# A change to a kernel

A Trainium2 kernel in Tile. Each change is traced through the code before it is run; then its result is given, and at the end why.

## The inputs

From the reference program:

~~~python
D_MODEL = 1024
BATCH = 1
SEQ = 512
DEPTH = 1
HEAD_DIM = 64
H_NSA = 4
H_DIL = 6
H_SB = 6
DIL_PAIRS = ((128, 1), (512, 4), (2048, 16))
N_DIL_GROUPS = len(DIL_PAIRS)
H_PER_DIL = H_DIL // N_DIL_GROUPS
CMP_LEN = 32
CMP_STRIDE = 16
CMP_HIDDEN = 128
SEL_BLOCK = 64
SEL_TOPK = 16
WIN_NSA = 512
Q_BLOCK = 128
D_FF = 4 * D_MODEL
N_SOFTMAX_HEADS = H_NSA + H_DIL
RMS_EPS = 1e-6
NEG_INF = -1e30
FORCE_BONUS = 1e4
NSA_Q_W = H_NSA * HEAD_DIM
NSA_KV_W = 6 * HEAD_DIM
NSA_GATE_W = 3 * H_NSA
DIL_W = 3 * H_DIL * HEAD_DIM
SB_W = 3 * H_SB * HEAD_DIM
D_PROJ = NSA_Q_W + NSA_KV_W + NSA_GATE_W + DIL_W + SB_W
PROJ_SPLITS = (NSA_Q_W, NSA_Q_W + NSA_KV_W, NSA_Q_W + NSA_KV_W + NSA_GATE_W,
               NSA_Q_W + NSA_KV_W + NSA_GATE_W + DIL_W)
D_CAT = (H_NSA + H_PER_DIL + H_SB) * HEAD_DIM
DEPTH_2 = 2
CHUNK = 64
N_MIXERS = 2
RWKV_HEAD = 64
RWKV_HEADS = D_MODEL // RWKV_HEAD
DECAY_LORA = 64
AAA_LORA = 64
MV_LORA = 32
GATE_LORA = 160
GN_EPS = 64e-5
CONV_WIDTH = 31
def setup_inputs(seed=0):
    out = dict(first_inputs(seed))
    for name, value in second_inputs(seed + 1).items():
        if name != "x":
            out[name + "_2"] = value
    return out
def setup_inputs(seed=0):
    import zlib
    import numpy as np
    out = dict(_drawn_inputs(seed))
    spreads = {}
    factors = {'norm_mix': 3.493,
     'qk_gain_nsa': 8.0,
     'qk_gain_dil': 8.0,
     'cmp_pe': 2.995,
     'mem_norm_g_2': 8.0,
     'norm_xattn_g_2': 8.0,
     'rwkv_w1_2': 3.434,
     'rwkv_w2_2': 3.43,
     'rwkv_ln_g_2': 3.316,
     'rwkv_ln_b_2': 8.0,
     'conv_b_in_2': 7.59,
     'conv_dw_b_2': 4.285,
     'conv_ln_g_2': 2.875,
     'conv_ln_b_2': 8.0,
     'conv_b_out_2': 5.16}
    for name, (base, spread) in spreads.items():
        noise = np.random.default_rng([zlib.crc32(name.encode()), seed]).standard_normal(out[name].shape)
        drawn = base * np.exp(spread * noise) if base else spread * noise
        out[name] = jnp.asarray(drawn.astype(out[name].dtype))
    for name, factor in factors.items():
        out[name] = (out[name] * factor).astype(out[name].dtype)
    return out
~~~

## The kernel

This version passes the check below. Parts that the changes do not touch are left out, as marked.

~~~python
import numpy as np
from contextlib import ExitStack, contextmanager
from itertools import zip_longest
import concourse.bacc as bacc
import concourse.bass as bass
import concourse.tile as tile
from concourse import mybir
from concourse.bass_utils import run_bass_kernel_spmd
F32 = mybir.dt.float32
F32R = mybir.dt.float32r
BF = mybir.dt.bfloat16
AF = mybir.ActivationFunctionType
ALU = mybir.AluOpType
AX = mybir.AxisListType
PSUM = bass.MemoryType.PSUM
P = 128
S = 512
D = 1024
KT = 8
# ... lines 20 to 22 left out
def pack(w, nb, kb=8):
    K, N = w.shape
    return w.reshape(K // (P * kb), kb, P, N // nb, nb).transpose(0, 3, 2, 1, 4).reshape(
        K // (P * kb), N // nb, P, kb * nb)
# ... lines 27 to 63 left out
def host(inp):
# ... lines 65 to 96 left out
    rows = np.concatenate([inp["w_out"][0][384:], inp["w_out"][0][:384]], 0)
# ... lines 98 to 125 left out
    a["conv_in"] = pack(w, 256)[0]
    a["conv_out"] = pack(b["conv_w_out"][0], 256)[0]
    r = {k[5:]: v[0] for k, v in b.items() if k.startswith("rwkv_") and v.shape[0]}
    for i in range(6):
        vec(f"mu{i}", fm(r["mu"][i]))
    for n in ("w0", "a0", "k_k", "k_a", "r_k", "ln_g", "ln_b"):
# ... lines 132 to 145 stand in the diff
    t = np.arange(S, dtype=np.float32)
    a["q_aug"] = np.stack([np.broadcast_to(heads[:, None], (10, S)), -heads[:, None] * t[None]])
    a["k_aug"] = np.stack([np.broadcast_to(t[None], (8, S)), np.ones((8, S), np.float32)])
    a["kc_aug"] = np.stack([16.0 * np.arange(32) + 31, np.ones(32)])
    a["c_f32"] = np.concatenate([consts()[k] for k in BF_CONSTS + R_CONSTS] + [
# ... lines 151 to 153 left out
class K:
    def __init__(self, ctx, tc, I, at):
        self.tc, self.nc, self.I, self.at = tc, tc.nc, I, at
        nc = self.nc
        e = lambda **k: ctx.enter_context(tc.tile_pool(**k))
        self.pool = lambda s, **k: s.enter_context(tc.tile_pool(reuse_waits="tile", **k))
        self.cp = e(name="cst", bufs=1)
        self.st = e(name="stat", bufs=1)
# ... lines 162 to 167 stand in the diff
        for i, (key, v) in enumerate(((1e-6, 1e-6), (64e-5, 64e-5), (1e-5, 1e-5), ("lnh", -np.log(2.0)),
                                      ("lnk", 14 * np.log(2.0)))):
            t = self.cp.tile([P, 1], F32, name=f"eps{i}")
            nc.vector.memset(t, float(v))
            self.epsc[key] = t
        nc.scalar.preload_act_table_set("natural_log_exp_and_others")
    def constants(self, pool, tags):
        nc, I = self.nc, self.I
# ... lines 176 to 195 left out
                    b = self.cp.tile([P, P], F32R, name="r_" + k)
# ... lines 197 to 201 left out
        b = self.cp.tile([P, P], BF, name="b_ident")
        nc.vector.tensor_copy(b, self.c["ident"])
        self.c["b_ident"] = b
    def tables(self, after):
        with self.tc.issue_after(after.ins):
            self.nc.scalar.preload_act_table_set("natural_log_exp_and_others")
    def v(self, name, i=0, rows=slice(0, P)):
        o, n = self.at[name]
        return self.vecs[rows, o + i:o + i + 1]
    def load_x(self):
        self.gain, self.xs = None, []
        self.xs_ = ExitStack()
        xp = self.pool(self.xs_, name="x", bufs=1, side="right")
# ... lines 215 to 217 left out
    def spill_x(self):
        d = self.tc.dram_tile([KT, P, S], F32, name="x_spill")
        for k in range(KT):
            self.nc.sync.dma_start(d[k], self.x[k])
        return d, self.xs_.close
    def psum(self, s, n, name="mm"):
        self.mm = self.pool(s, name=name, bufs=n, space=PSUM)
    def wpool(self, s, n=2, raw=2, side=None):
        self.wh = self.pool(s, name="wh", bufs=n, side=side)
        self.wr = self.pool(s, name="wr", bufs=raw, side=side)
    @contextmanager
    def queued(self, ins):
        with ExitStack() as s:
            for i in ins:
                s.enter_context(self.tc.issue_after(i.ins))
            yield
    def weights(self, src, n, lo_on=None, cut=1, before=None):
        nc = self.nc
        w = src.shape[-1]
        hi = self.wh.tile([P, w], F32R, name="whi")
        lo = self.wh.tile([P, w], F32R, name="wlo")
        for q in range(cut):
            if before:
# ... lines 241 to 251 stand in the diff
        lo = pool.tile(shape or [P, S], F32R, name=tag + "l", bufs=bufs)
        if gain is None:
            nc.scalar.copy(hi, src)
            nc.vector.tensor_tensor(lo, src, hi.bitcast(F32), op=ALU.subtract)
        else:
            nc.scalar.activation(hi, src, AF.Copy, scale=gain)
            nc.vector.scalar_tensor_tensor(lo, src, gain, hi.bitcast(F32), op0=ALU.mult, op1=ALU.subtract)
        return hi, lo
    def mm3(self, ps, wh, wl, xh, xl, start, stop):
        nc = self.nc
        nc.tensor.matmul(ps, wl, xh, start=start, stop=False)
        nc.tensor.matmul(ps, wh, xl, start=False, stop=False)
        nc.tensor.matmul(ps, wh, xh, start=False, stop=stop)
    def lin_fm(self, w, xs, m, n=P, order=None, nt=S, ps=None):
        if ps is None:
            ps = self.mm.tile([P, S], F32, name="ps")[:, :nt]
        wh, wl = w
        last = len(xs) - 1
        for k, (xh, xl) in enumerate(xs):
            kk = order[k] if order else k
            self.mm3(ps, wh[:, kk, m * P:m * P + n], wl[:, kk, m * P:m * P + n], xh, xl, k == 0, k == last)
        return ps
    def lin_outer(self, ws, xs, order=None):
        pss = [self.mm.tile([P, S], F32, name="ps") for _ in range(2 * len(ws))]
        last = len(xs) - 1
        for k, (xh, xl) in enumerate(xs):
            kk = order[k] if order else k
            for i, ps in enumerate(pss):
                wh, wl = ws[i // 2]
# ... lines 281 to 283 left out
    def lin_tm(self, w, xs, n, outer=False):
        wh, wl = w
        last = len(xs) - 1
        for tiles in [range(4)] if outer else [[i] for i in range(4)]:
            pss = [self.mm.tile([P, S], F32, name="ps")[:, :n] for _ in tiles]
# ... lines 289 to 292 left out
            yield from pss
    def rstd_from(self, pool, ps, tag, n=S, eps=1e-6, out=None, scale=1.0, bias="lnh", bufs=1):
        nc = self.nc
        tile = lambda nm: pool.tile([P, n], F32, name=tag + ("_t" if bufs == 2 else nm), bufs=bufs)
        t = tile("_t")
        nc.scalar.activation(t, ps, AF.Ln, scale=scale, bias=self.epsc[eps] if eps else 0.0)
# ... lines 299 to 305 stand in the diff
            nc.vector.tensor_tensor(t, ps, t, op=ALU.mult)
# ... lines 307 to 327 stand in the diff
        if self.gain != gain or len(self.xs) < KT:
            self.next_norm(gain)
            for i in range(KT):
# ... lines 331 to 338 stand in the diff
        nc = self.nc
        acc = None
        for k, x in enumerate(tiles):
            q = pool.tile([P, S], F32, name=tags[k > 0], bufs=2 if k else 1)
            nc.scalar.activation(q, x, AF.Square)
            if acc is None:
                acc = q
            else:
                (eng or nc.vector).tensor_tensor(acc, acc, q, op=ALU.add)
        return pool, acc, tags
    def rms_end(self, sums):
        pool, acc, tags = sums
        self.rstd = out = self.st.tile([P, S], F32, name="rms")
        ps = self.mm.tile([P, S], F32, name="ps")
        self.nc.tensor.matmul(ps, self.c["ones_d"], acc, start=True, stop=True)
        self.rstd_from(pool, ps, tags[1][:-2], out=out, bufs=2)
        return out
class Cut:
    def __init__(self, t):
        self.t, self.at, self.n = t, {}, 0
    def tile(self, shape, dt=F32, name=None, bufs=1):
        if name not in self.at:
# ... lines 361 to 366 stand in the diff
    e = k.pool
    sps = ExitStack()
    k.psum(sps, 7)
    yp = e(sy, name="fb_y", bufs=1)
    keep = e(st, name="fb_keep", bufs=1)
# ... lines 372 to 376 left out
    rcol = keep.tile([P, 8], F32, name="rcol")
    gcm = keep.tile([P, 4, 4], F32, name="gcm")
    gcv = gate.rearrange("p i (h b) -> p i h b", b=3)
# ... lines 380 to 386 left out
    mp = e(sm, name="fb_mem", bufs=1, side="right")
# ... lines 388 to 401 left out
                nc.tensor.matmul(z[:, :P], c["b_ident"], c["m_strict"], start=False, stop=True)
# ... lines 403 to 418 left out
                        nc.tensor.matmul(z[:, off:n], c["r_" + wt], gg, start=False, stop=False, skip_group_check=True)
                        nc.tensor.matmul(z[:, off:n], c["r_" + wt], ggh, start=False, stop=last, skip_group_check=True)
# ... lines 421 to 428 left out
    with ExitStack() as s1:
        xp = e(s1, name="fb_x", bufs=1)
        k.wh = e(s1, name="wh", bufs=2)
        tp = e(s1, name="fb_t", bufs=2)
        k.wr = e(s1, name="wr", bufs=2)
        xs, xt = [], sq + sk + stk
# ... lines 435 to 441 left out
        sums = k.rms_begin(xt, xp, eng=nc.gpsimd)
# ... lines 443 to 447 left out
        def qknorm(ps, gains, outs, scale=1.0):
            raw = xp.tile([P, S], F32, name="rms_t", bufs=2)
# ... lines 450 to 453 left out
                ms = k.mm.tile([P, S], F32, name="ps")
# ... lines 455 to 464 left out
        def token_major(b, w=None):
            n = 256 if b < 3 else 140
            m = min(n, 896 - b * 256)
            w = w or k.weights(k.I["w_in_tm"][b] if b < 3 else k.I["w_in_tl"], n, cut=2)
            for i, ps in enumerate(k.lin_tm(w, xs, n, outer=b == 0)):
                if b + i == 0:
                    k.rms_end(sums)
                    psc = k.mm.tile([P, S], F32, name="ps")
                    for j in range(4):
                        nc.tensor.transpose(psc[:, j * P:j * P + P], k.rstd[:, j * P:j * P + P], c["ident"])
                    nc.vector.tensor_copy(rcol[:, :4], psc.rearrange("p (i q) -> p i q", q=P)[:, :, 0])
                nc.scalar.activation(V[:, i, b * 256:b * 256 + m], ps[:, :m], AF.Copy, scale=rcol[:, i:i + 1])
                if b == 3:
                    nc.scalar.activation(gate[:, i], ps[:, 128:140], AF.Copy, scale=rcol[:, i:i + 1])
            if b == 3:
                k.tables(nc.scalar.activation(gate, gate, AF.Sigmoid))
        def feature_major(b, w=None):
# ... lines 482 to 507 left out
                    qknorm(ps, [k.v("gd1", 0, r) for r in hs], [ka[0:64, h], ka[0:64, h + 1]])
        def room(name):
            return yp.tile([P, S], F32R, name=name).bitcast(F32)
        def compress():
            cut = Cut(room("y2h"))
            for i in range(4):
                nc.vector.tensor_scalar(gcm[:, i], gcv[:, i, :, 0], c["has_cmp"][:, i:i + 1], None, op0=ALU.mult)
            w2 = room("y2l")[:, :128].rearrange("p (a b) -> p a b", b=64)
            nc.sync.dma_start(w2.rearrange("p a b -> p (a b)"), k.I["cmp_w2"])
            ps = op.tile([P, S], F32, name="o")
            for j in range(2):
                rhs = room("y0h").rearrange("p (l n) -> p l n", n=32)
                o0, _ = k.at[f"pe{j}"]
                src = bass.AP(tensor=stk[j].tensor, offset=stk[j].offset, ap=[list(stk[j].ap[0]), [2, 16], [16, 31]])
                nc.vector.tensor_tensor(rhs[:, :, :31], src,
                                        k.vecs[:, o0:o0 + 16].unsqueeze(2).to_broadcast([P, 16, 31]), op=ALU.add)
                for l in range(16):
                    if l % 4 == 0:
                        w1 = room(("y0l", "y1h", "y1l")[l // 4 % 3]).rearrange("p (b c) -> p b c", c=P)
# ... lines 527 to 529 left out
            hid = cut.tile([P, 64], name="hid").rearrange("p (j n) -> p j n", n=32)
# ... lines 531 to 538 left out
            nc.scalar.activation(ksq, ps[:64, :31], AF.Square)
            vc = cut.tile([31, 64], name="vc")
            nc.scalar.copy(vc, ps[:31, 64:128])
            ps = op.tile([P, S], F32, name="o")
            nc.tensor.matmul(ps[:, :31], c["blk64"][0:64, :], ksq, start=True, stop=True)
            y = k.rstd_from(cut, ps[:, :31], "ckn", 31)
            nc.vector.scalar_tensor_tensor(kc[0:64, :31], kraw, k.v("gn1", 0, hs[0]), y[0:64],
                                           op0=ALU.mult, op1=ALU.mult)
            yield
            ps = op.tile([P, S], F32, name="o")
            pv = ps.rearrange("p (h i n) -> p h i n", h=4, i=4)
            for h in range(4):
                for i in range(4):
                    nc.tensor.matmul(pv[:, h, i, :31], qa[:, h, i * P:i * P + P], kc[:, :31], start=True, stop=True)
# ... lines 553 to 569 left out
        feature_major(0, wf)
        sps.close()
        op = e(s0, name="fb_o", bufs=1, space=PSUM)
        sp = e(s0, name="fb_s", bufs=3, space=PSUM)
        k.psum(sps, 4)
        stick_breaking(0)
        token_major(1)
        feature_major(1)
# ... lines 578 to 595 stand in the diff
    ap = e(st, name="fb_a", bufs=2)
    def pair(srcs, dsts, o, vs, start, stop):
        for src, dst, copy in zip(srcs, dsts, (nc.scalar.copy, nc.vector.tensor_copy)):
            last = copy(dst, src)
        for h in range(2):
            i = nc.tensor.matmul(o[hs[h]], vs[h], dsts[h], start=start, stop=stop, skip_group_check=True)
            if h == 0:
                tc.add_manual_dep(i.ins, last.ins.name, mybir.DependencyInfo(
                    mybir.DependencyClass.Sync, mybir.DependencyReason.DATA), reason="both heads")
    def transpose_pv(probs, o, vsl, starts, stop):
        js = sorted({j for _, j in probs[0]}, reverse=True)
        for j in js:
            qs = [i for i in range(4) if (i, j) in probs[0]]
            lo, n = qs[0], len(qs)
# ... lines 610 to 639 left out
                    nc.tensor.matmul(z[:, n - P:n], c["b_ident"], c["m_causal"], start=False, stop=True)
# ... lines 641 to 667 left out
                    nc.tensor.matmul(z[:, b * P:b * P + P], c["b_ident"], c[mk[g][0 if b == nb - 1 else 1]],
                                     start=False, stop=(b == nb - 1))
# ... lines 670 to 689 left out
    k.wr = e(sm, name="wr", bufs=2, side="right")
    k.wh = e(sm, name="wh", bufs=2, side="right")
# ... lines 692 to 695 left out
    k.wpool(so, side="right")
# ... lines 697 to 705 left out
        ps = k.lin_fm(w, [ys[i] for i in (3, 4, 5, 0, 1)], 0, ps=fl.tile([P, S], F32, name="fl"))
# ... lines 707 to 710 left out
    with ExitStack() as s1:
        k.psum(s1, 8)
        k.open_linear(pad=12288)
        k.next_norm("norm_mlp")
        for m in range(KT):
            ps = k.lin_fm(w, [ys[2]], m)
            nc.vector.tensor_tensor(k.x[m], ps, k.x[m], op=ALU.add)
            k.norm_x(m)
        so.close()
        mlp(k)
# ... lines 721 to 727 stand in the diff
    for b in range(4):
        w = k.weights(blocks[b], 256)
        if outer and b == 0:
# ... lines 731 to 736 stand in the diff
            else:
                nc.vector.tensor_tensor(k.x[i], ps, k.x[i], op=ALU.add)
            if gain is not None:
                k.norm_x(i)
def mlp(k):
    nc, tc = k.nc, k.tc
    with ExitStack() as s1:
        hp = [k.pool(s1, name=f"ml_h{i}", bufs=1) for i in range(2)]
        tp = k.pool(s1, name="ml_t", bufs=2)
        xs, sums = k.normed("norm_mlp")
        for ch in range(4):
            hid = []
            for b in range(4):
                w = k.weights(k.I["w_up"][ch * 4 + b], 256)
                pss = [k.lin_fm(w, xs, m) for m in range(2)]
                if ch + b == 0:
                    rstd = k.rms_end(sums)
                for m, ps in enumerate(pss):
                    t = tp.tile([P, S], F32, name="ht")
                    nc.vector.scalar_tensor_tensor(t, ps, 0.0, rstd, op0=ALU.max, op1=ALU.mult)
                    f = 2 * b + m
# ... lines 758 to 764 stand in the diff
        t = xp.tile([P, 256], F32, name="mem", bufs=2)
        nc.sync.dma_start(t, k.I["mem"][i])
        xs.append(k.split(xp, t, f"mg{i}", gain=k.v("mem_norm", i), shape=[P, 256]))
        q = qp.tile([P, S], F32, name="rms_t", bufs=2)[:, :256]
        nc.scalar.activation(q, t, AF.Square)
        if acc is not None:
            nc.vector.tensor_tensor(q, acc, q, op=ALU.add)
        acc = q
    ps = k.mm.tile([P, S], F32, name="ps")
    nc.tensor.matmul(ps[:, :256], k.c["ones_d"], acc, start=True, stop=True)
    rstd = k.rstd_from(tp, ps[:, :256], "qkn", 256, out=xp.tile([P, 256], F32, name="mem", bufs=2))
    psc = k.mm.tile([P, S], F32, name="ps")
    for i in range(2):
        nc.tensor.transpose(psc[:, i * P:i * P + P], rstd[:, i * P:i * P + P], k.c["ident"])
    nc.vector.tensor_copy(rcol, psc.rearrange("p (i q) -> p i q", q=P)[:, :2, 0])
    return xs, rstd, rcol
def mem_kv(k, xp, mm, xs, rstd, rcol):
    nc, tc = k.nc, k.tc
    KB = 2
# ... lines 784 to 807 left out
def xattn(k, l):
    nc, tc, c = k.nc, k.tc, k.c
    with ExitStack() as s1:
        op = k.pool(s1, name="xa_o", bufs=1)
        os = []
        with ExitStack() as s2:
            k.psum(s2, 3)
            sp = k.pool(s2, name="xa_s", bufs=5, space=PSUM)
            kvp = k.pool(s2, name="xa_kv", bufs=1)
            lp = k.pool(s2, name="xa_l", bufs=2)
# ... lines 818 to 824 stand in the diff
                q = []
                for m, ps in enumerate(pss):
                    t = k.xg.tile([P, S], F32, name="rms_t", bufs=2)
                    nc.vector.scalar_tensor_tensor(t, ps, 0.0625, rstd, op0=ALU.mult, op1=ALU.mult)
                    q.append(k.split(qp, t, f"q{m}"))
                return q
            def memory():
                km, vh, vl = [], kvp.tile([P, 2, D], F32R, name="vmh"), kvp.tile([P, 2, D], F32R, name="vml")
# ... lines 833 to 864 left out
                    p = qp.tile([P, 256], F32, name="xp")
# ... lines 866 to 879 left out
def ffn(k, l):
    nc, tc = k.nc, k.tc
    with ExitStack() as s1:
        k.psum(s1, 8)
        hp = k.pool(s1, name="ff_h", bufs=1)
        tp = k.pool(s1, name="ff_t", bufs=2)
        xs, sums = k.normed(f"norm_ffn{l}")
# ... lines 887 to 891 left out
        for nk in (8, 8, 6):
            hid = []
            for i in range(nk):
# ... lines 895 to 897 left out
                if f == 0:
                    rstd = k.rms_end(sums)
# ... lines 900 to 909 left out
                if f == 21:
                    k.tables(act)
                nc.vector.tensor_tensor(cv[1], cv[0], cv[1], op=ALU.mult)
                hid.append(k.split(hp, cv[1], f"hid{i}"))
                f += 1
# ... lines 915 to 921 stand in the diff
    with ExitStack() as s1:
        k.psum(s1, 6)
        stp = k.pool(s1, name="cf_st", bufs=1, space=PSUM)
        cp = k.pool(s1, name="cf_c", bufs=1)
        wh = k.wh, k.wh, k.pool(s1, name="cf_w", bufs=1)
        conv = [cp.tile([P, S], F32, name=f"conv{m}") for m in range(KT)]
        mean = cp.tile([P, S], F32, name="mean")
        sums = [stp.tile([P, S], F32, name=f"sum{i}") for i in range(2)]
        with ExitStack() as s2:
            tp = k.pool(s2, name="cf_t", bufs=2)
            xs, sums_ = k.normed("norm_mix1")
            rstd = None
# ... lines 934 to 946 left out
                sg = tp.tile([P, S], F32, name="sg_t")
# ... lines 948 to 955 left out
                ps = k.mm.tile([P, S], F32, name="ps")
# ... lines 957 to 993 left out
                    ps = k.mm.tile([P, S], F32, name="ps")
                    nc.tensor.matmul(ps, c["ones_d"], o, start=True, stop=True)
# ... lines 996 to 1000 left out
                    nc.tensor.matmul(sums[i], c["ones_d"], r, start=(m == 0), stop=(m == KT - 1))
# ... lines 1002 to 1008 left out
                    convolved(m - 1, *u)
                v, u = vn, un
# ... lines 1011 to 1021 stand in the diff
            nc.gpsimd.tensor_tensor(conv[m], conv[m], mean, op=ALU.subtract)
            nc.vector.scalar_tensor_tensor(t, conv[m], k.v("conv_ln_g", m), rs, op0=ALU.mult, op1=ALU.mult)
            act = nc.scalar.activation(t, t, AF.Silu, bias=k.v("conv_ln_b", m))
            if m == KT - 1:
                k.tables(act)
            ys.append(k.split(tp, t, f"cys{m}"))
        residual(k, k.I["conv_out"], ys, bias="conv_b_out", outer=True, gain="norm_xattn1")
def final(k, out):
# ... lines 1030 to 1042 stand in the diff
    nc, tc, c = k.nc, k.tc, k.c
    scr = tc.dram_tile([KT, P, 6, S], F32, name="rk_scr")
    vs = ExitStack()
    with ExitStack() as s1:
# ... lines 1047 to 1050 left out
        o0, _ = k.at["mu0"]
        nc.vector.tensor_scalar(omu, k.vecs[:, o0:o0 + 48], -1.0, 1.0, op0=ALU.mult, op1=ALU.add)
        scm = hp.tile([P, NCH, 64], F32, name="scm")
        hp.tile([P, 400], F32, name="pad")
# ... lines 1055 to 1071 stand in the diff
                t = tp.tile([P, S], F32, name="mx")
                if first:
                    with tc.issue_after(last[m - 2].ins) if m > 1 else ExitStack():
                        nc.vector.scalar_tensor_tensor(h[m][:, 1:], k.x[m], k.v("norm_mix0", m), rstd, op0=ALU.mult, op1=ALU.mult)
                    nc.scalar.activation(t, h[m][:, 0:S], AF.Copy, scale=k.v(f"mu{i}", m))
                else:
                    nc.gpsimd.tensor_scalar(t, h[m][:, 0:S], k.v(f"mu{i}", m), None, op0=ALU.mult)
                stt = nc.vector.scalar_tensor_tensor(t, h[m][:, 1:], omu[:, i * 8 + m:i * 8 + m + 1], t, op0=ALU.mult, op1=ALU.add)
                last.append(stt)
                out.append(k.split(pool, t, f"mx{m}"))
            return out
# ... lines 1083 to 1095 stand in the diff
                for m in range(2):
                    ps = k.lin_fm(w, xs, m) if w else pss[2 * b + m]
# ... lines 1098 to 1120 stand in the diff
                    nc.scalar.activation(sg, ps, AF.Sigmoid, bias=k.v("r_w0", m))
                    nc.vector.tensor_tensor_scan(t, scm.rearrange("p a b -> p (a b)"), sg, 0.0, op0=ALU.mult, op1=ALU.add)
# ... lines 1123 to 1159 stand in the diff
                        xh, xl = xs[4 * q + kk]
                        k.mm3(ps, wh[:, kk, ms], wl[:, kk, ms], xh, xl, q + kk == 0, q == 1 and kk == 3)
                    if q == 0:
                        yield
            for m, ps in enumerate(pss):
                t = vp.tile([P, S], F32, name="ev")
# ... lines 1166 to 1169 left out
def rwkv_core(k, scr, filler, vstack, xsp):
# ... lines 1171 to 1175 left out
    with ExitStack() as s1, ExitStack() as s2:
        hA = k.pool(s1, name="rc_ha", bufs=2)
        cp = k.pool(s2, name="rc_c", bufs=1)
        tp = k.pool(s2, name="rc_t", bufs=2)
        ep = k.pool(s2, name="rc_e", bufs=1)
        pp = k.pool(s2, name="rc_p", bufs=2)
        mm = k.pool(s1, name="rc_mm", bufs=1, space=PSUM)
        pt = k.pool(s1, name="rc_pt", bufs=2, space=PSUM)
        pc = k.pool(s1, name="rc_pc", bufs=1, space=PSUM)
        py = k.pool(s1, name="rc_py", bufs=2, space=PSUM)
        NZ = 4
        N_ = [cp.tile([P, 4, P], F32, name=f"N{i}") for i in range(NZ)]
        for n in N_:
            nc.vector.tensor_copy(n, c["ident"].unsqueeze(1).to_broadcast([P, 4, P]))
# ... lines 1190 to 1196 stand in the diff
        two_i = c["two_i"].unsqueeze(1).to_broadcast([P, 4, P])
        one_i = ide.unsqueeze(1).to_broadcast([P, 4, P])
# ... lines 1199 to 1201 left out
        def prep(p, PL):
# ... lines 1203 to 1211 left out
            BK = pp.tile([P, NCH, 2, 64], F32, name="BK", bufs=2)
# ... lines 1213 to 1217 left out
            ps = mm.tile([P, S], F32, name="ps")
# ... lines 1219 to 1247 left out
                ps = mm.tile([P, S], F32, name="ps")
# ... lines 1249 to 1256 left out
        def unit(g, ops, pr):
            hf = par = g % 2
            p, AR, BK, bo, pl = ops
            N, Z = N_[count[0] % NZ], Z_[count[0] % 2]
            count[0] += 1
            ME = held(g % 3).tile([P, 2, 4, P], F32, name="ME")
            RB = held(g % 3).tile([64, 2, 4, 64], F32, name="RB")
# ... lines 1264 to 1328 left out
            UV, XV = values(g)
# ... lines 1330 to 1352 left out
        def chain(hf, us, UV, XV, XN, PL, yps):
            nonlocal SP
            for u in range(4):
# ... lines 1356 to 1380 left out
                for pr in range(2):
                    ME, RB, _, _ = us[pr]
# ... lines 1383 to 1418 left out
        vs = {}
# ... lines 1420 to 1423 left out
        def output_begin(s):
# ... lines 1425 to 1433 left out
            for b in range(4):
                wh, wl = k.weights(k.I["r_w_o"][b], 256)
                if b == 3:
                    tail["w"] = k.weights(k.I["r_w_ot"], D)
                for m in range(2):
# ... lines 1439 to 1441 left out
                    for i, (xh, xl) in enumerate(zs):
                        ms = slice(m * P, m * P + P)
                        k.mm3(ps, wh[:, i, ms], wl[:, i, ms], xh, xl, i == 0, i == 5)
                        yield
                    nc.vector.tensor_tensor(o, ps, o, op=ALU.add)
                    part.append(o)
        def output_end():
# ... lines 1449 to 1454 stand in the diff
        PRI, STEPS, EARLY = 50, 24, 2
        TAIL, NQ = (1, 6), 0
        quads, running, ready, side = {}, [], {}, []
        def advance(n=1):
            for _ in range(n):
                if running:
                    g, gen = running.pop(0)
# ... lines 1462 to 1491 left out
        for _ in filler(lambda: py.tile([P, S], F32, name="y")):
# ... lines 1493 to 1536 left out
        for _ in out:
            pass
        output_end()
        s2.close()
def build(tc, I, O, at, parts=("first", "rwkv", "x0", "f0", "conf", "x1", "f1", "final")):
    with ExitStack() as ctx:
        k = K(ctx, tc, I, at)
# ... lines 1544 to 1550 stand in the diff
                list(k.constants(tp, ("a", "b")))
                for i in range(KT):
# ... lines 1553 to 1559 stand in the diff
            k.lin_.close()
        if "final" not in parts:
            for i in range(KT):
                tc.nc.sync.dma_start(O["out"][i], k.x[i])
        k.xs_.close()
def kernel(**inputs):
    arrays, at = host(inputs)
    nc = bacc.Bacc("TRN2", target_bir_lowering=False, num_devices=1)
    I = {n: nc.dram_tensor(n, a.shape, F32, kind="ExternalInput").ap() for n, a in arrays.items()}
# ... lines 1569 to 1573 left out
~~~

## The check

Each version is built for the chip and then run in the instruction-level simulator with its race detector on. The run must end, and the outputs must be finite and agree with the reference within bounds. A version can fail by a data race, a semaphore race, a deadlock, NaN or inf, wrong values, a read of memory that it has not written, or a refusal by the build. The simulator fills memory that was never written with NaN and refuses most reads of bytes that still belong to an earlier tile. Tile gives a tile its slot at its first write; tiles of one tag take their slots in the order in which the code first writes them, while other ready work may be reordered; a deadlock over slots is found when the kernel is built. The race detector takes semaphore waits and drains, with what follows from them, as order. Queue order serves between TensorE's matmuls and transposes, except in the row-tile case below; on another engine it does not order a compute instruction's write after an earlier compute instruction's read, whatever the distance. It also counts as data races, when nothing orders them, two engines on one PSUM bank and 32-partition quadrant, reads included; two matmuls from different row tiles of one tiling mode into one bank and quadrant; and two Pool instructions in which different Q7 cores both read or both write the same 16 partitions, the cores being counted from each operand's start partition. A wait on an engine's compute instruction covers its earlier compute instructions. Most reads of SBUF or PSUM bytes last written under another tensor's name are refused, padding included.

## Change 1, to the kernel above

~~~diff
--- before.py
+++ after.py
@@ -132,14 +132,15 @@
         vec("r_" + n, fm(r[n]))
     for n in ("w_r", "w_k", "w_v"):
         a["r_" + n] = pack(r[n], 256)[0]
-    z64 = np.zeros((D, 64), np.float32)
     a["r_w_o"] = pack(r["w_o"][:768], 256, 6)[0]
     a["r_w_ot"] = pack(r["w_o"][768:], D, 2)[0, 0]
-    a["r_w1"] = pack(np.concatenate([r["w1"], z64], 1), P)[0, 0]
-    a["r_a1"] = pack(np.concatenate([z64, r["a1"]], 1), P)[0, 0]
-    a["r_wa2"] = np.concatenate([r["w2"], r["a2"]], 0)
-    a["r_g1"] = pack(np.concatenate([r["g1"], np.zeros((D, 96), np.float32)], 1), 256)[0, 0]
-    a["r_g2"] = pack(np.concatenate([r["g2"], np.zeros((96, D), np.float32)], 0), D, 2)[0, 0]
+    twice = lambda w, axis: np.concatenate([w, w], axis)
+    for n in "wa":
+        a[f"r_{n}1"] = pack(twice(r[n + "1"], 1), P)[0, 0]
+        a[f"r_{n}2"] = twice(r[n + "2"], 0)
+    g1, g2, z = r["g1"], r["g2"], np.zeros((D, 32), np.float32)
+    a["r_g1"] = pack(np.concatenate([g1] + [g1[:, P:]] * 2 + [z], 1), 256)[0, 0]
+    a["r_g2"] = pack(np.concatenate([g2] + [g2[P:]] * 2 + [z.T], 0), D, 2)[0, 0]
     a["vecs"] = np.concatenate(cols, 1)
     sl = slopes()
     heads = np.concatenate([sl[6:], sl[:6]])
@@ -162,6 +163,8 @@
         nv = I["vecs"].shape[1]
         self.head = self.cp.tile([P, KT], F32, name="head")
         nc.sync.dma_start(self.head, I["vecs"][:, :KT])
+        self.acc = self.lin_ = None
+        self.ahead = []
         self.vecs = self.cp.tile([P, nv], F32, name="vecs")
         self.c = {}
         self.epsc = {}
@@ -241,11 +244,25 @@
                 before(q)
             m = slice(q * w // cut, (q + 1) * w // cut)
             raw = self.wr.tile([P, w // cut], F32, name="raw")
-            nc.sync.dma_start(raw, src[:, m])
+            self.last_load = nc.sync.dma_start(raw, src[:, m])
             a = nc.scalar.copy(hi[:, m], raw)
             b = (lo_on or nc.vector).tensor_tensor(lo[:, m], raw, hi[:, m].bitcast(F32), op=ALU.subtract)
         self.last_split = a, b
         return hi.rearrange("p (k n) -> p k n", n=n), lo.rearrange("p (k n) -> p k n", n=n)
+    def stacked(self, src, n, rows):
+        nc = self.nc
+        w = src.shape[-1]
+        hi = self.wh.tile([P, w], F32R, name="whi")
+        raw = self.wr.tile([P, w], F32, name="raw")
+        nc.sync.dma_start(raw, src)
+        nc.scalar.copy(hi, raw)
+        low = lambda to, r, m: nc.vector.tensor_tensor(to, raw[r, m], hi[r, m].bitcast(F32), op=ALU.subtract)
+        low(hi[rows, w - n:], rows, slice(w - n, w))
+        if w == n:
+            return hi
+        lo = self.wh.tile([P, w - n], F32R, name="wlo")
+        low(lo, slice(0, P), slice(0, w - n))
+        return hi, lo
     def split(self, pool, src, tag, gain=None, shape=None, bufs=None):
         nc = self.nc
         hi = pool.tile(shape or [P, S], F32R, name=tag + "h", bufs=bufs)
@@ -299,7 +316,7 @@
         h = tile("_h")
         nc.scalar.activation(h, t, AF.Exp, scale=-0.5, bias=self.epsc[bias])
         t = tile("_t")
-        nc.scalar.activation(t, h, AF.Square, scale=2.0)
+        self.last_square = nc.scalar.activation(t, h, AF.Square, scale=2.0)
         if eps:
             nc.vector.scalar_tensor_tensor(t, ps, eps, t, op0=ALU.add, op1=ALU.mult)
         else:
@@ -307,21 +324,24 @@
         y = out if out is not None else h
         nc.vector.scalar_tensor_tensor(y, t, 3.0, h, op0=ALU.subtract, op1=ALU.mult, reverse0=True)
         return y
-    def open_linear(self, side=None, pad=0):
-        self.lin_ = ExitStack()
-        self.xg = self.pool(self.lin_, name="xg", bufs=1, side=side)
+    def open_linear(self, pad=0):
+        self.lin_ = self.lin_ or ExitStack()
+        self.xg = self.pool(self.lin_, name="xg", bufs=1)
         if pad:
             self.xg.tile([P, pad // 4], F32, name="pad")
-        self.wpool(self.lin_, side=side)
+        if self.ahead:
+            self.wr = Turns([self.wr, self.pool(self.lin_, name="wr", bufs=1)])
+        else:
+            self.wpool(self.lin_)
     def next_norm(self, gain):
         self.gain, self.xs, self.acc = gain, [], None
-    def norm_x(self, i):
+    def norm_x(self, i, c=slice(0, S)):
         if self.gain:
             self.xs.append(self.split(self.xg, self.x[i], f"xg{i}", gain=self.v(self.gain, i)))
-        q = self.xg.tile([P, S], F32, name="rms_t" if i else "rms_a", bufs=2 if i else 1)
-        self.nc.scalar.activation(q, self.x[i], AF.Square)
+        q = self.xg.tile([P, S], F32, name="rms_t", bufs=2) if i else self.st.tile([P, S], F32, name="rms")
+        self.nc.scalar.activation(q[:, c], self.x[i][:, c], AF.Square)
         if i:
-            self.nc.vector.tensor_tensor(self.acc, self.acc, q, op=ALU.add)
+            self.nc.vector.tensor_tensor(self.acc[:, c], self.acc[:, c], q[:, c], op=ALU.add)
         else:
             self.acc = q
     def normed(self, gain):
@@ -331,8 +351,8 @@
                 self.norm_x(i)
         self.gain = None
         return self.xs, self.squares()
-    def squares(self):
-        return self.xg, self.acc, ("rms_a", "rms_t")
+    def squares(self, pool=None, tag="rms_t"):
+        return pool or self.xg, self.acc, ("", tag)
     def rms(self, tiles, pool):
         return self.rms_end(self.rms_begin(tiles, pool))
     def rms_begin(self, tiles, pool, tags=("rms_a", "rms_t"), eng=None):
@@ -361,6 +381,12 @@
             self.at[name] = self.n
             self.n += shape[1]
         return self.t[:shape[0], self.at[name]:self.at[name] + shape[1]]
+class Turns:
+    def __init__(self, pools):
+        self.pools, self.n = pools, {}
+    def tile(self, shape, dt, name):
+        i = self.n[name] = self.n.get(name, -1) + 1
+        return self.pools[i % len(self.pools)].tile(shape, dt, name=name)
 def first_block(ctx, k):
     nc, tc, c = k.nc, k.tc, k.c
     st, sy = ExitStack(), ExitStack()
@@ -578,18 +604,19 @@
         feature_major(2)
         stick_breaking(1)
         stick_breaking(2)
-        token_major(3)
         mem = mem_begin(k, mp, xp, tp, rcol[:, 4:6])
         feature_major(4)
         feature_major(3)
         comp = compress()
         next(comp)
         token_major(2)
+        token_major(3)
+        feature_major(5)
         while late:
             late.pop()()
         sc, vc = next(comp)
-        for b in range(5, 8):
-            feature_major(b)
+        feature_major(6)
+        feature_major(7)
         late.pop()()
     sps.close()
     fl = e(s0, name="fb_fl", bufs=4, space=PSUM)
@@ -721,7 +748,7 @@
     k.lin_.close()
     k.lin_ = None
     sy.close()
-def residual(k, blocks, xs, order=None, bias=None, outer=False, gain=None):
+def residual(k, blocks, xs, order=None, bias=None, outer=False, gain=None, halves=False):
     nc = k.nc
     if gain is not None:
         k.next_norm(gain)
@@ -731,6 +758,12 @@
             pss = k.lin_outer([w], xs, order)
         for m in range(2):
             i = 2 * b + m
+            if halves and i == KT - 1:
+                for c in HALVES:
+                    ps = k.lin_fm(w, [(xh[:, c], xl[:, c]) for xh, xl in xs], m, nt=S // 2)
+                    nc.vector.tensor_tensor(k.x[i][:, c], ps, k.x[i][:, c], op=ALU.add)
+                    k.norm_x(i, c)
+                break
             ps = pss[i] if outer and b == 0 else k.lin_fm(w, xs, m, order=order)
             if bias:
                 nc.vector.scalar_tensor_tensor(k.x[i], ps, k.v(bias, i), k.x[i], op0=ALU.add, op1=ALU.add)
@@ -758,7 +791,6 @@
                     nc.scalar.activation(t, t, AF.Square)
                     hid.append(k.split(hp[ch % 2], t, f"hid{f}"))
             residual(k, k.I["w_down"][ch * 4:ch * 4 + 4], hid, outer=True, gain="" if ch == 3 else None)
-        k.rms_end(k.squares())
 def mem_begin(k, xp, qp, tp, rcol):
     nc, xs, acc = k.nc, [], None
     for i in range(KT):
@@ -818,7 +850,7 @@
             xs, sums = k.normed(f"norm_xattn{l}")
             qp = k.pool(s2, name="xa_q", bufs=2)
             def query(h):
-                w = k.weights(k.I[f"xq{l}"][h], 256)
+                w = k.ahead.pop(0) if k.ahead else k.weights(k.I[f"xq{l}"][h], 256)
                 bank = (lambda: sp.tile([P, S], F32, name="xpt", tag="xpt", bufs=2)) if h == 1 else lambda: None
                 return [k.lin_fm(w, xs, m, ps=bank()) for m in range(2)]
             def scaled(pss):
@@ -915,7 +947,7 @@
             if nk == 8:
                 residual(k, k.I[f"ffn_out{l}"][(f // 8 - 1) * 4:(f // 8) * 4], hid, outer=True)
             else:
-                residual(k, k.I[f"ffn_outt{l}"], hid, outer=True, gain=None if l else "norm_mix1")
+                residual(k, k.I[f"ffn_outt{l}"], hid, outer=True, gain="" if l else "norm_mix1", halves=l)
 def conformer(k):
     nc, tc, c = k.nc, k.tc, k.c
     W, PE_TAPS, POOL_TAPS = 31, (5,) * 5 + (6, 9, 16), (6,) * 6 + (5, 0)
@@ -1011,11 +1043,13 @@
             summed(KT - 1)
         k.wh = wh[0]
         tp = k.pool(s1, name="cf_n", bufs=1)
+        var = tp.tile([P, S], F32, name="var")
+        nc.scalar.activation(var, sums[0], AF.Square)
         nc.scalar.copy(mean, sums[0])
-        var = tp.tile([P, S], F32, name="var")
-        nc.scalar.activation(var, mean, AF.Square)
         nc.vector.tensor_tensor(var, sums[1], var, op=ALU.subtract)
         rs = k.rstd_from(tp, var, "cln", eps=1e-5)
+        with tc.issue_after(k.last_square.ins):
+            nc.scalar.preload_act_table_set("silu_and_others")
         ys = []
         for m in range(KT):
             t = tp.tile([P, S], F32, name="cy", bufs=3)
@@ -1030,13 +1064,27 @@
     nc = k.nc
     with ExitStack() as s1:
         k.psum(s1, 2)
-        rp = k.pool(s1, name="fin_r", bufs=1)
-        tp = k.pool(s1, name="fin", bufs=3)
-        rstd = k.rms(k.x, rp)
-        for i in range(KT):
-            t = tp.tile([P, S], F32, name="fo")
-            nc.vector.scalar_tensor_tensor(t, k.x[i], k.v("final_norm", i), rstd, op0=ALU.mult, op1=ALU.mult)
-            nc.sync.dma_start(out[i], t)
+        tp = k.pool(s1, name="fin", bufs=1)
+        pool, acc, _ = k.squares() if k.acc else k.rms_begin(k.x, tp)
+        fo = tp.tile([P, KT, S], F32, name="fo")
+        rstd = k.st.tile([P, S], F32, name="rms")
+        for i in (3, 4, 5):
+            nc.scalar.activation(k.x[i], k.x[i], AF.Copy, scale=k.v("final_norm", i))
+        for h, c in enumerate(HALVES):
+            ps = k.mm.tile([P, S], F32, name="ps")[:, :S // 2]
+            nc.tensor.matmul(ps, k.c["ones_d"], acc[:, c], start=True, stop=True)
+            k.rstd_from(tp, ps, f"r{h}", n=S // 2, out=rstd[:, c])
+            lo = 0
+            for n in (3, 3, 2):
+                for i in range(lo, lo + n):
+                    if lo == 3:
+                        nc.gpsimd.tensor_tensor(fo[:, i, c], k.x[i][:, c], rstd[:, c], op=ALU.mult)
+                    else:
+                        nc.vector.scalar_tensor_tensor(fo[:, i, c], k.x[i][:, c], k.v("final_norm", i), rstd[:, c],
+                                                       op0=ALU.mult, op1=ALU.mult)
+                nc.sync.dma_start(out[lo:lo + n, :, c].rearrange("k p s -> p k s"), fo[:, lo:lo + n, c])
+                lo += n
+HALVES = (slice(0, S // 2), slice(S // 2, S))
 NCH = 8
 DEC = float(np.exp(-0.5))
 def rwkv(k):
@@ -1055,17 +1103,22 @@
         nc.gpsimd.memset(scm, 1.0)
         nc.gpsimd.memset(scm[:, :, 0:1], 0.0)
         tp = k.pool(s1, name="rk_t", bufs=2)
-        k.wr = k.pool(s1, name="wr", bufs=2)
         mp = k.pool(s1, name="rk_m", bufs=1)
         ev = k.pool(s1, name="rk_e", bufs=3)
-        ev.tile([P, 4758], F32, name="pad", bufs=1)
-        k.wh = k.pool(s1, name="wh", bufs=2)
-        wx = k.pool(s1, name="rk_wx", bufs=1)
+        wa = k.pool(s1, name="rk_wa", bufs=1)
+        wa.tile([P, 1024], F32, name="pad")
+        k.wr = k.pool(s1, name="wr", bufs=2)
+        sf = s1.enter_context(ExitStack())
+        k.wh = k.pool(sf, name="rk_wf", bufs=2)
         for m in range(KT):
             nc.gpsimd.memset(h[m][:, 0:1], 0.0)
         first = [k.weights(k.I["r_w_k"][b], 256) for b in range(2)]
-        rstd = k.rstd
-        xsp, xend = k.spill_x()
+        with k.queued(k.last_split) if k.acc else ExitStack():
+            rstd = k.rms_end(k.squares(tp, "sg_t")) if k.acc else k.rstd
+        with k.queued([k.last_load]):
+            xsp, xend = k.spill_x()
+        with tc.issue_after(k.last_square.ins):
+            nc.scalar.preload_act_table_set("sigmoid_and_others")
         def mix(i, pool, first=False):
             out, last = [], []
             for m in range(KT):
@@ -1083,13 +1136,14 @@
         def stored(j, m, t):
             nc.sync.dma_start(scr[m, :, j], t)
         def big(i, nm, j, pool, first=()):
-            with k.queued(k.last_split[:1]) if first else ExitStack():
-                xs = mix(i, pool, first)
+            xs = mix(i, pool, first)
+            yield
             pss, third = [], None
             if first:
-                wh, k.wh = k.wh, wx
+                k.wh = wa
                 third = k.weights(k.I[nm][2], 256)
-                k.wh = wh
+                sf.close()
+                k.wh = Turns([k.pool(s1, name="rk_wb", bufs=1), wa])
                 pss = k.lin_outer(first, xs)
             for b in range(4):
                 w = third if b == 2 and third else k.weights(k.I[nm][b], 256) if 2 * b >= len(pss) else None
@@ -1098,23 +1152,24 @@
                     t = ev.tile([P, S], F32, name="ev")
                     (nc.scalar.copy if m else nc.vector.tensor_copy)(t, ps)
                     stored(j, 2 * b + m, t)
-        rows = (slice(0, 64), slice(64, P))
+        low, high = slice(0, 64), slice(64, P)
         def lora(j, pool):
-            r = rows[j]
             xs = mix(1 if j == 0 else 4, pool)
             w = k.weights(k.I["r_w1" if j == 0 else "r_a1"], P, lo_on=nc.gpsimd if j == 0 else None)
-            wa2 = k.weights(k.I["r_wa2"], D)
+            w2 = k.stacked(k.I["r_w2" if j == 0 else "r_a2"], D, high)
             ps = k.lin_fm(w, xs, 0)
+            yield
             la = tp.tile([P, S], F32, name="la", bufs=1)
             lh = tp.tile([P, S], F32R, name="lah", bufs=1)
             ll = tp.tile([P, S], F32R, name="lal", bufs=1)
-            nc.scalar.activation(la[r], ps[r], AF.Tanh if j == 0 else AF.Copy)
-            nc.scalar.copy(lh[r], la[r])
-            nc.vector.tensor_tensor(ll[r], la[r], lh[r].bitcast(F32), op=ALU.subtract)
+            nc.scalar.activation(la, ps, AF.Tanh if j == 0 else AF.Copy)
+            nc.scalar.copy(lh, la)
+            nc.vector.tensor_tensor(ll[low], la[low], lh[low].bitcast(F32), op=ALU.subtract)
             for m in range(KT):
                 ps = k.mm.tile([P, S], F32, name="ps")
                 ms = slice(m * P, m * P + P)
-                k.mm3(ps, wa2[0][r, 0, ms], wa2[1][r, 0, ms], lh[r], ll[r], True, True)
+                nc.tensor.matmul(ps, w2[:, ms], lh, start=True, stop=False)
+                nc.tensor.matmul(ps, w2[low, ms], ll[low], start=False, stop=True)
                 t = ev.tile([P, S], F32, name="ev")
                 if j == 0:
                     sg = tp.tile([P, S], F32, name="sg_t")
@@ -1123,37 +1178,54 @@
                 else:
                     act = nc.scalar.activation(t, ps, AF.Sigmoid, bias=k.v("r_a0", m))
                 stored(j, m, t)
-            return act if j else None
+            if j:
+                k.tables(act)
         def gates(pool):
             xs = mix(5, pool)
             w = k.weights(k.I["r_g1"], 256)
-            g2 = k.weights(k.I["r_g2"], D)
-            gs = []
-            for m in range(2):
-                ps = k.lin_fm(w, xs, m)
-                t = tp.tile([P, S], F32, name="sg_t")
-                nc.scalar.activation(t, ps, AF.Sigmoid)
-                gs.append(k.split(tp, t, ("la", "lb")[m], bufs=1))
+            hi, lo = k.stacked(k.I["r_g2"], D, slice(32, 64))
+            ps = k.lin_fm(w, xs, 0)
+            t = tp.tile([P, S], F32, name="sg_t")
+            nc.scalar.activation(t, ps, AF.Sigmoid)
+            gh, gl = k.split(tp, t, "la", bufs=1)
+            ps = k.lin_fm(w, xs, 1, 96, ps=k.mm.tile([P, S], F32, name="ps")[:96])
+            t = tp.tile([P, S], F32, name="sg_t")[:96]
+            nc.scalar.activation(t, ps, AF.Sigmoid)
+            yield
+            g3 = tp.tile([P, S], F32R, name="la", bufs=1)[:96]
+            nc.scalar.copy(g3, t)
+            nc.vector.tensor_tensor(g3[64:], t[64:], g3[64:].bitcast(F32), op=ALU.subtract)
             for m in range(KT):
-                ps = k.lin_fm(g2, gs, m)
+                ps = k.mm.tile([P, S], F32, name="ps")
+                ms = slice(m * P, m * P + P)
+                k.mm3(ps, hi[:, ms], lo[:, ms], gh, gl, True, False)
+                nc.tensor.matmul(ps, hi[:96, D + m * P:D + m * P + P], g3, start=False, stop=True)
                 t = ev.tile([P, S], F32, name="ev")
                 nc.scalar.copy(t, ps)
                 stored(5, m, t)
-        big(2, "r_w_k", 2, mp, first)
+        done = lambda gen: list(gen)
+        done(big(2, "r_w_k", 2, mp, first))
         xend()
         vp = k.pool(vs, name="rk_v", bufs=1, side="right")
-        lora(0, vp)
-        big(0, "r_w_r", 3, mp)
-        gates(vp)
-        k.tables(lora(1, mp))
+        vh = k.pool(vs, name="rk_vh", bufs=2, side="right")
+        vr = k.pool(vs, name="rk_vr", bufs=1, side="right")
+        l0, b0, gs, l1 = lora(0, vp), big(0, "r_w_r", 3, mp), gates(vp), lora(1, mp)
+        next(l0)
+        next(b0)
+        done(l0)
+        done(b0)
+        done(gs)
+        next(l1)
         xs = mix(3, vp)
-    k.wh = k.pool(vs, name="rk_vh", bufs=2, side="right")
-    k.wr = k.pool(vs, name="rk_vr", bufs=2, side="right")
+        k.wh, k.wr = vh, vr
+        half = lambda b, q: k.weights(k.I["r_w_v"][b][:, q * D:q * D + D], 256)
+        ahead = [half(0, q) for q in range(2)]
+        done(l1)
     def values(psum):
         for b in range(4):
             pss = [psum() for _ in range(2)]
             for q in range(2):
-                wh, wl = k.weights(k.I["r_w_v"][b][:, q * D:q * D + D], 256)
+                wh, wl = ahead.pop(0) if ahead else half(b, q)
                 for m, ps in enumerate(pss):
                     for kk in range(4):
                         ms = slice(m * P, m * P + P)
@@ -1190,7 +1262,7 @@
         Z_ = [[cp.tile([P, 4, P], BF, name=f"Z{l}_{i}") for l in range(5)] for i in range(2)]
         for i in range(2):
             for l in range(5):
-                nc.scalar.copy(Z_[i][l], c["b_ident"].unsqueeze(1).to_broadcast([P, 4, P]))
+                nc.gpsimd.tensor_copy(Z_[i][l], c["b_ident"].unsqueeze(1).to_broadcast([P, 4, P]))
         mrw = c["m_rw"]
         bid = c["b_ident"]
         ide = c["ident"]
@@ -1449,6 +1521,10 @@
             zs, part, w = [tail[6], tail[7]], tail["part"], tail["w"]
             vstack.close()
             k.load_x()
+            k.lin_ = ExitStack()
+            k.wpool(k.lin_, raw=1, side="right")
+            with k.queued([k.last_load]):
+                k.ahead = [k.weights(k.I["xq0"][h], 256, lo_on=e) for h, e in enumerate((nc.vector, nc.gpsimd))]
             for m in range(KT):
                 ps = k.lin_fm(w, zs, m, ps=pt.tile([P, 4, P], F32, name=f"pt{m % 2}").rearrange("p a b -> p (a b)"))
                 nc.vector.tensor_tensor(k.x[m], ps, part[m], op=ALU.add)
@@ -1544,7 +1620,6 @@
         steps = {"first": lambda: first_block(ctx, k), "rwkv": lambda: rwkv(k), "x0": lambda: xattn(k, 0),
                  "f0": lambda: ffn(k, 0), "conf": lambda: conformer(k), "x1": lambda: xattn(k, 1),
                  "f1": lambda: ffn(k, 1), "final": lambda: final(k, O["out"])}
-        k.lin_ = None
         if "first" not in parts:
             with tc.tile_pool(name="ctmp", bufs=1) as tp, tc.tile_pool(name="cps", bufs=1, space=PSUM) as k.mm:
                 k.load_x()
@@ -1553,7 +1628,7 @@
                     tc.nc.sync.dma_start(k.x[i], I["x"][i])
                 k.rms(k.x, tp)
         for p in parts:
-            if p[0] == "x" and not k.lin_:
+            if p[0] == "x" and (k.ahead or not k.lin_):
                 k.open_linear()
             steps[p]()
         if k.lin_:
~~~

### Trace

1. Hunks in order.
 - `host`: doubled `r_w1`, `r_w2`, `r_a1`, `r_a2`; the tail of `g1`/`g2` is repeated.
 - `K`: `acc`, `lin_`, `ahead` initialised; `last_load` recorded; `stacked` added; `last_square` recorded.
 - `open_linear`, `norm_x`: the accumulator moves to `st` tag `rms`, with half columns allowed. `squares` gains a pool and tag.
 - `Turns`: alternates between pools by name.
 - `first_block`: `token_major(3)` moves from before `mem_begin` to after `token_major(2)`; `feature_major(5)` moves earlier.
 - `residual`, `mlp`, `ffn`: halves for the last tile, gain `""`, and `rms_end` leaves `mlp`.
 - `xattn`: pops `ahead`.
 - `conformer`: `var` is read from PSUM; table preload.
 - `final`: two halves, one `fo` tile, Pool multiplies.
 - `rwkv`: pools `rk_wa`, `rk_wf`, `rk_wb`; generators; `values` takes weights made ahead.
 - `rwkv_core`: `Z_` on Pool; `xq0` weights made early. `build`: the condition for `open_linear`.

2. Host shapes. `g1` is 1024x160, so 160+32+32+32 = 256 columns. `g2` is 160+32+32+32 = 256 rows, and `pack(..., D, 2)` gives 128x2048. The second block holds `g2[128:160]` at partitions 0-31, 32-63 and 64-95, with zeros above. The shapes agree.

3. Does `stacked` form the three products? For `r_w2`, w = n = 1024. `hi` is rounded on 128 rows, then rows 64-127 become raw minus hi. `matmul(ps, w2[:, ms], lh)` gives hi·lh + lo·lh, and the second matmul on rows 0-63 adds hi·ll. `lh` is valid on rows 64-127 because `r_w1` is doubled. For the gates, rows 0-31 are hi, 32-63 lo, 64-95 hi, against `g3` hi, hi, low. The three terms are complete. The K=64 matmul always sits on row tile 0, and the other spans the array, so two row tiles of one mode do not meet.

4. Tags in `lora` and `gates`. `la` is written in `l0`, then as `g3`, then in `l1` after `next(l1)` stopped at `ps`. Each earlier tile has had its last reader by then. In `Turns`, `whi` and `wlo` count separately, and every tile goes to a pool with its own slot for that name. Nothing crosses.

5. Is `first` still readable after `sf.close()`, when `k.lin_outer(first, xs)` follows the close? Releases depend on all accessors of a tile, and the first write to `rk_wb` is at b = 3, after that read in the code. Whether the builder accepts a read after its pool is closed is not settled by the printed lines, so this stays a risk.

6. `norm_x` and tag `rms` with one slot. In `rms_end`, the first write of `out` is the last operation of `rstd_from`, after the matmul that read `acc`. In `final`, the write of `rstd[:, 0:256]` needs the slot of `acc`, whose last reader is the matmul of half 1, later in the code. Is that a cycle? That matmul takes the second of two `mm` banks and needs only `acc`; nothing it needs comes from `rstd`. Ready work may go ahead, so a cycle does not form.

7. The `halves` path. At i = 7 the trips are columns 0:256 and 256:512. Each computes `ps`, adds to `x[7][:, c]`, squares it and adds it into `acc[:, c]`. All columns of `acc` are filled, and the `break` ends b = 3, the last block.

8. The reordered part of `first_block`. The list is now `mem_begin`, `feature_major(4)`, `feature_major(3)`, `comp = compress()`, `next(comp)`, `token_major(2)`, `token_major(3)`. Which buffers did `token_major(3)` fill? With b = 3, n = 140 and m = 128, it writes `V[:, i, 768:896]` and
 `nc.scalar.activation(gate[:, i], ps[:, 128:140], AF.Copy, scale=rcol[:, i:i + 1])`
 for i = 0..3, and then `k.tables(nc.scalar.activation(gate, gate, AF.Sigmoid))`.

9. Who reads `gate`? `gcv = gate.rearrange("p i (h b) -> p i h b", b=3)` is a view of the same bytes. `compress` begins with `cut = Cut(room("y2h"))` and then
 `nc.vector.tensor_scalar(gcm[:, i], gcv[:, i, :, 0], c["has_cmp"][:, i:i + 1], None, op0=ALU.mult)`
 for i = 0..3. These stand before any `yield` of the generator, so the first `next(comp)` issues them. Neither the function nor this call is altered by the diff.

10. By hand, before the change: `token_major(3)` writes `gate[:, 0..3]` and applies the sigmoid; then `next(comp)` reads `gcv[:, 0, :, 0]` (columns 0, 3, 6, 9 of `gate[:, 0]`), a read-after-write dependency that Tile covers. After the change: i = 0 reads those four columns with no traced writer, and i = 3 likewise. The sigmoid comes two calls later. Tile takes dependencies from the order in which instructions are traced, so the later write becomes a write after a read, and the reads are held ahead of it.

11. Could another line fill `gate` first? The only printed writes are the two in `token_major`, both under `b == 3`. `b == 3` was formerly called ahead of `compress`, and the moved call is the only printed one with that argument. Lines 372 to 376 and 380 to 386 are left out; an initial fill there would turn this into a wrong gate value, but no printed line shows one. `gate` would be read before it has a first write, so its bytes are unwritten or an earlier tile's.

12. Remaining places. `V[:, i, 768:896]` also comes later; its readers are partly left out. In `xattn`, `ahead` holds both `wh` slots until queries 0 and 1; the order against `memory()` is left out. In `conformer`, `var` and `mean` both read `sums[0]` on ACT, which is harmless. The `fo` slices in `final` are each written before their DMA.

13. Weighing. The read of `gate` in step 10 happens on every schedule and early in the kernel, before the sites of steps 5 and 12. It is expected to be met as a read of unwritten or foreign bytes rather than as NaN at an output. Wrong values would follow only if a hidden line fills `gate`. The forecast is a failure by reading `gate` before `token_major(3)` writes it.

Verdict before the run: it reads memory that it has not written, or goes out of bounds (chance of passing: 4 in 100).

### Result

The version read memory that it had not written, or went out of bounds.

~~~text
RuntimeError: Attempt to read data for sbuf tensor gate_88 (id: 17) accessed memory that's uninitialized
~~~

## Trying a fix

Step 10 found it: `gate_88` is the `gate` tile, read through `gcv` before `token_major(3)` writes it. The repair moves the `gcm` loop behind the bare `yield` of `compress`, so it is traced after that call and the new order of calls stays.

~~~diff
--- before.py
+++ after.py
@@ -537,6 +537,4 @@
         def compress():
             cut = Cut(room("y2h"))
-            for i in range(4):
-                nc.vector.tensor_scalar(gcm[:, i], gcv[:, i, :, 0], c["has_cmp"][:, i:i + 1], None, op0=ALU.mult)
             w2 = room("y2l")[:, :128].rearrange("p (a b) -> p a b", b=64)
             nc.sync.dma_start(w2.rearrange("p a b -> p (a b)"), k.I["cmp_w2"])
@@ -572,4 +570,6 @@
                                            op0=ALU.mult, op1=ALU.mult)
             yield
+            for i in range(4):
+                nc.vector.tensor_scalar(gcm[:, i], gcv[:, i, :, 0], c["has_cmp"][:, i:i + 1], None, op0=ALU.mult)
             ps = op.tile([P, S], F32, name="o")
             pv = ps.rearrange("p (h i n) -> p h i n", h=4, i=4)
~~~

The second `next(comp)` follows `token_major(3)`, so all four `gcm` reads come after the sigmoid of `gate`. No tile or byte is added. The readers of `gcm` are not printed; they likely stand after this `yield`, and an earlier one would read `gcm` unwritten. The failure came at run time, so the build had already accepted the slots and the closed pool of step 5. A later fault may still have been hidden. Chance of passing: 86 in 100.

The patched version passed the check.

The run confirms the cause and the forecast, though not on a chip. The patch cures the fault and keeps the change's call order, giving up only the earlier place of four small multiplies. The forecast's "all four `gcm` reads" is inexact: those instructions read `gcv` and write `gcm`. Its guess that the left-out readers of `gcm` likely follow the `yield` fits the pass. For the check, no other printed place needs mending.

## Why change 1 failed

Tile takes dependencies from the order in which the code makes the accesses, so a write made later cannot feed an earlier read. Before the change, only the call order protected the loop.

A chip would raise no such error. It would put whatever SBUF held into `gcm`, which is never recomputed in the printed lines, so wrong gates are likely (not run).

The trace in hindsight. The verdict before the run was right, by the real cause. Steps 8 to 10 decided it.

Recounted: 12 gate columns give 0, 3, 6, 9; both 256 totals in step 2 hold.

Step 11 left open an initial fill of `gate` in left-out lines; the message shows that none covered all the bytes read. Step 5 left open whether `first` may be read after `sf.close()`. The failing version was built and reached a simulated read, and the patched version keeps those lines and passes, so the builder accepts them. The answer of step 6 for `final`, and the `xattn` order and the readers of `V` that step 12 left open, are likewise borne out for the check by the patched version.

To carry over. When a change moves a call that fills a tile, list the reads of that tile, through views included, in every call that it passes, and check that each read that needs this fill still follows it. A `next()` on a generator makes only the accesses up to its next `yield`.
